# A change to a kernel

A Trainium2 kernel in raw Bass for eight cores. Each change is traced through the code before it is run; then its result is given, and at the end why.

## The inputs

From the reference program:

~~~python
D_MODEL = 1024
BATCH = 4
SEQ = 4096
DEPTH = 1
HEAD_DIM_A = 64
N_HEADS_A = 8
WIDTH_A = N_HEADS_A * HEAD_DIM_A
DILATED_BRANCHES = ((128, 1), (512, 4), (2048, 16))
N_HEADS_B = 8
QK_NOPE_DIM = 64
QK_ROPE_DIM = 32
V_HEAD_DIM = 64
QK_HEAD_DIM_B = QK_NOPE_DIM + QK_ROPE_DIM
Q_LORA_RANK = 768
KV_LORA_RANK = 256
WIDTH_B = N_HEADS_B * V_HEAD_DIM
ROPE_THETA = 10000.0
MIX_WIDTH = WIDTH_A + WIDTH_B
D_FF = 4 * D_MODEL
REL_BUCKETS = 32
REL_MAX_DIST = 2048
Q_BLOCK = 128
EPS = 1e-6
IN_SPLITS = (WIDTH_A, WIDTH_A, WIDTH_A, Q_LORA_RANK, KV_LORA_RANK, QK_ROPE_DIM)
IN_WIDTH = sum(IN_SPLITS)
def setup_inputs(seed: int = 0) -> dict:
    key = jax.random.key(seed)
    ks = jax.random.split(key, 20)
    f32 = jnp.float32
    def nrm(k, shape, fan_in):
        return jax.random.normal(k, shape, f32) * (fan_in ** -0.5)
    def gain(k, n):
        return 1.0 + 0.05 * jax.random.normal(k, (n,), f32)
    x = jax.random.normal(ks[0], (BATCH, SEQ, D_MODEL), f32)
    offset = jax.random.randint(ks[1], (BATCH, 1), 0, 1024, dtype=jnp.int32)
    positions = jnp.arange(SEQ, dtype=jnp.int32)[None, :] + offset
    return {
        "x": x,
        "positions": positions,
        "norm_mix_g": gain(ks[2], D_MODEL),
        "w_in": nrm(ks[3], (D_MODEL, IN_WIDTH), D_MODEL),
        "qnorm_a_g": gain(ks[4], HEAD_DIM_A),
        "knorm_a_g": gain(ks[5], HEAD_DIM_A),
        "rel_bias": 0.5 * jax.random.normal(ks[6], (REL_BUCKETS, N_HEADS_A), f32),
        "cq_norm_g": gain(ks[7], Q_LORA_RANK),
        "ckv_norm_g": gain(ks[8], KV_LORA_RANK),
        "w_uq": nrm(ks[9], (Q_LORA_RANK, N_HEADS_B * QK_HEAD_DIM_B), Q_LORA_RANK),
        "w_ukv": nrm(ks[10], (KV_LORA_RANK, N_HEADS_B * (QK_NOPE_DIM + V_HEAD_DIM)), KV_LORA_RANK),
        "qnorm_b_g": gain(ks[11], QK_HEAD_DIM_B),
        "knorm_b_g": gain(ks[12], QK_HEAD_DIM_B),
        "w_o": nrm(ks[13], (MIX_WIDTH, D_MODEL), MIX_WIDTH),
        "norm_ffn_g": gain(ks[14], D_MODEL),
        "w_ff1": nrm(ks[15], (D_MODEL, D_FF), D_MODEL),
        "w_ff2": nrm(ks[16], (D_FF, D_MODEL), D_FF),
    }
~~~

## The kernel

This version passes the check below. Parts that the changes do not touch are left out, as marked.

~~~python
import math
import contextlib
import numpy as np
import concourse.bass as bass
import concourse.mybir as mybir
from concourse.bass_utils import run_bass_kernel_spmd
F32 = mybir.dt.float32
BF16 = mybir.dt.bfloat16
I32 = mybir.dt.int32
AF = mybir.ActivationFunctionType
ALU = mybir.AluOpType
AXX = mybir.AxisListType.X
S = 4096
D = 1024
NOWN = 2048
EPS = 1e-6
LU = 2304
# ... lines 18 to 24 left out
class Arena:
# ... lines 26 to 34 left out
    def b16(self, n, parts=128):
        off = self.alloc(2 * n)
        return self.ap[0:parts, off // 2: off // 2 + n]
    def f32(self, n, parts=128, dt=F32):
        off = self.alloc(4 * n)
        return self.ap[0:parts, off // 2: off // 2 + 2 * n].bitcast(dt)
# ... lines 41 to 44 left out
    def wait_ge(self, sem, value):
        if value > self.known.get(id(sem), 0):
            self.known[id(sem)] = value
            self.e.wait_ge(sem, value)
def r3(ap, b):
    return ap.rearrange("p (a b) -> p a b", b=b)
class Order:
# ... lines 52 to 57 left out
    def add(self, *step):
        self.steps.append(step)
# ... lines 60 to 71 left out
    def later(self, slots, fn):
        self.due.append((self.slot + slots, fn))
# ... lines 74 to 84 left out
            self.turn()
    def cut(self):
# ... lines 87 to 99 stand in the diff
        return [lambda: x(0), lambda: x(1), lambda: (tr(0), x(2)), lambda: (tr(1), x(3)), lambda: tr(2), lambda: tr(3)]
    def normed(tag, s, t):
        b, u = O.ring("P", PB)
# ... lines 103 to 105 left out
        def stats():
            O.add("st", tag, s, t, b, u, n, O.use(6), O.nth("stg"))
        O.later(2, stats)
    def ck(s, j):
        b, u = O.ring("P", PB)
# ... lines 111 to 161 left out
    def slots(s):
        M = s // 2
# ... lines 164 to 176 left out
        out += [lambda j=j: vb(s, j) for j in range(4)]
        if own:
# ... lines 179 to 184 stand in the diff
    for s in range(8):
        main = slots(s)
# ... lines 187 to 197 left out
def units_a(M):
    out = []
    for i in range(max(0, 4 * M - 8), 4 * M + 4):
        for other in (0, 1):
            if other and i < 4 * M - 7:
                continue
            i0, i1 = max(i, 4 * M), min(i + 8 - other, 4 * M + 3) + 1
            out.append((8 * (i // 4) + 4 * other + i % 4, i0 - 4 * M, i1 - 4 * M, 2 * (i0 - i) + other))
    first = [v for v in out if v[0] == 8 * M]
# ... lines 207 to 213 left out
def order_attention(O, kind, tiles, lag):
    groups = []
    for load, M, h, units in tiles:
        f = O.nth("f")
        for k, unit in enumerate(units):
            groups.append((load, M, h, f, unit, k == 0, k == len(units) - 1))
    g0 = O.so_far("g")
    def score(k):
        load, M, h, f, unit, first, last = groups[k]
        g = O.nth("g")
        if first:
            O.add("ld", load + 1)
        O.add("S", kind, g, load, M, h, unit, first)
    def value(k):
        load, M, h, f, unit, first, last = groups[k]
# ... lines 229 to 240 stand in the diff
            if kind == "a":
                O.add("ma", g0 + k, load, unit)
            elif unit[2]:
                O.add("mb", g0 + k, O.nth("mb"), unit)
        if k >= lag:
            value(k - lag)
        O.turn()
    return O.cut()
def order_ffn(O):
    for i in range(16 + 3):
        if i < 16:
            for half in range(2):
                b, u = O.ring("wo", PB)
                O.add("wo", i, half, b, u)
# ... lines 255 to 268 left out
def build_program():
    nc = bass.Bass("TRN2", target_bir_lowering=False)
    def din(name, shape, dt=F32):
        return nc.dram_tensor(name, list(shape), dt, kind="ExternalInput").ap()
    def scratch(name, shape, dt=BF16):
        return nc.dram_tensor(name, list(shape), dt, kind="Internal").ap()
    xr = din("xr", [S, D])
# ... lines 276 to 291 left out
    out_d = nc.dram_tensor("out", [NOWN, D], F32, kind="ExternalOutput").ap()
    uscr = scratch("uscr", [8, 128, LU])
# ... lines 294 to 300 left out
    h1_d = scratch("h1_d", [NOWN, D], F32)
    rd_d = scratch("rd_d", [32, 1024], F32)
    O = Order()
# ... lines 304 to 311 stand in the diff
        arena_t = es.enter_context(nc.sbuf_tensor("arena", [128, ARENA_BYTES // 2], BF16))
        pairT = [es.enter_context(nc.psum_tensor(f"pp{i}", [128, 1024], F32)) for i in range(4)]
        def sem(name):
            return es.enter_context(nc.semaphore(name))
        pairs = [p[:] for p in pairT]
        ps = [pairs[b // 2][:, (b % 2) * 512:(b % 2) * 512 + 512] for b in range(8)]
        full = [sem(f"full{b}") for b in range(8)]
        free = [sem(f"free{b}") for b in range(8)]
        bar = sem("phase_end")
        con_sp, con_gp, con_ms = sem("con_sp"), sem("con_gp"), sem("con_ms")
        w_ck, w_ka, w_cq, w_ukv_in, w_va, w_uq_in, w_qa = (sem(n) for n in (
            "w_ck", "w_ka", "w_cq", "w_ukv_in", "w_va", "w_uq_in", "w_qa"))
# ... lines 324 to 330 stand in the diff
        ck_ss, ck_ln, ck_rs, kr_raw = sem("ck_ss"), sem("ck_ln"), sem("ck_rs"), sem("kr_raw")
        kr_tmp, kr_rot, krs_out = sem("kr_tmp"), sem("kr_rot"), sem("krs_out")
        stat_free = sem("stat_free")
        kb_sq, kst_done, ssk_ln, rk_done = sem("kb_sq"), sem("kst_done"), sem("ssk_ln"), sem("rk_done")
        va_out = [sem(f"va_out{i}") for i in range(2)]
        vb_out = [sem(f"vb_out{i}") for i in range(2)]
        va_one, vb_one = sem("va_one"), sem("vb_one")
        cq_sq, cqs_done, rq_ln, rq_done = sem("cq_sq"), sem("cqs_done"), sem("rq_ln"), sem("rq_done")
        q_sq, q_tmp, q_rope, q_red, q_ln, q_rs, q_n, qb_out = (sem(n) for n in (
# ... lines 340 to 352 stand in the diff
        o_out = [sem(f"o_out{i}") for i in range(2)]
        A = Arena(arena_t, ARENA_BYTES)
        ident, onesblk, tri = A.b16(128), A.b16(128), A.b16(128)
        gcols = A.f32(32)
        ones1 = A.b16(1)
        gkn, seen = A.f32(1), A.f32(32)
        rkB3 = r3(A.f32(256), 8)
        small = A.f32(16)
        base = A.top
        Wck3 = r3(A.b16(8 * 288), 288)
        Wka3, Wva3, Wqa3 = (r3(A.b16(8 * 512), 512) for _ in range(3))
# ... lines 364 to 370 stand in the diff
        lnv = A.f32(512)
        rstd = [A.f32(512) for _ in range(2)]
# ... lines 373 to 375 left out
        junk_c, junk_r = A.b16(256), A.f32(32)
        ckt3 = r3(A.b16(4 * 256), 256)
        ckT3 = r3(A.b16(2 * 512), 512)
        krw3, krt3 = r3(A.f32(128), 32), r3(A.f32(128), 32)
        krm3 = r3(A.f32(128), 32)
        krr3 = r3(A.b16(128), 32)
        krs = A.b16(512)
        sqk = [A.b16(512) for _ in range(2)]
# ... lines 384 to 386 left out
        VbS = [A.b16(8 * 4 * 65).rearrange("p (h n d) -> p h n d", h=8, n=4, d=65) for _ in range(2)]
        cq3, sqc3 = r3(A.b16(6 * 512), 512), r3(A.b16(6 * 512), 512)
# ... lines 389 to 395 left out
        qn3 = [r3(A.b16(768), 96) for _ in range(2)]
        QbS3 = r3(A.b16(8 * 512, parts=96), 512)
        grow = A.f32(64)
        invf_row = A.f32(16)
        end_p = A.top
# ... lines 401 to 408 stand in the diff
        sin_tm, cos_tm = st.f32(512), st.f32(512)
        pti, ptf = st.f32(32, dt=I32), st.f32(32)
        assert st.top <= trig_end
        A.top = base
        mixA3 = r3(A.b16(4 * 2048), 2048)
        mixB3 = r3(A.b16(4 * 2048), 2048)
        mix_end = A.top
        W13 = r3(A.b16(8 * 4096), 4096)
        Wo = A.b16(8 * 1024)
        Wo3 = r3(Wo, 1024)
        w1_end = A.top
        KV = []
# ... lines 421 to 427 stand in the diff
        rcp = [A.f32(8) for _ in range(2)]
        PA = []
        A.top = mix_end
        for i in range(2):
            PA.append(dict(TT=r3(A.b16(2 * NTT), NTT), K=A.b16(S), Q=A.b16(NOWN), V=r3(A.b16(32 * 130), 130)))
        assert A.top <= w1_end
        A.top = w1_end
        W2lo3, W2hi3 = r3(A.b16(24 * 1024), 1024), r3(Wo, 1024)
        hnT4 = A.b16(4 * 8 * 512).rearrange("p (c k t) -> p c k t", c=4, k=8, t=512)
# ... lines 437 to 442 stand in the diff
        def pe_p(q, e):
            for t in plan_p:
                k = t[0]
                if k == "tt":
                    _, h, n, b, u = t
                    w = min(512, LU - n * 512)
# ... lines 449 to 453 left out
                elif k == "tr":
                    _, n, b, u = t
                    q.wait_ge(con_gp, 48)
                    q.wait_ge(xs_done, n + 1)
                    q.wait_ge(free[b], u)
                    pst = ps[b].bitcast(BF16)
                    for kk in range(8):
                        mm = e.transpose(pst[:, kk * 128:(kk + 1) * 128], xs_p[n % 2][:, kk * 128:(kk + 1) * 128], ident)
                    mm.then_inc(full[b], 1)
                elif k == "ck":
# ... lines 464 to 467 left out
                    for kk in range(8):
                        mm = e.matmul(ps[b][:, 0:288], lhsT=xnT3[s % 2][:, kk, j * 128:(j + 1) * 128], rhs=Wck3[:, kk, :],
                                      start=(kk == 0), stop=(kk == 7))
                    mm.then_inc(full[b], 1)
                elif k == "pj":
# ... lines 473 to 477 left out
                    W = Wka3 if tag == "ka" else Wqa3
                    for kk in range(8):
                        mm = e.matmul(ps[b], lhsT=W[:, kk, ft * 128:(ft + 1) * 128], rhs=xnT3[s % 2][:, kk, :],
# ... lines 481 to 488 left out
                elif k == "va":
# ... lines 490 to 492 left out
                    for kk in range(8):
                        mm = e.matmul(ps[b], lhsT=xnT3[s % 2][:, kk, j * 128:(j + 1) * 128], rhs=Wva3[:, kk, :],
                                      start=(kk == 0), stop=(kk == 7))
                    mm.then_inc(full[b], 1)
                elif k == "cq":
# ... lines 498 to 500 left out
                    for kk in range(8):
                        mm = e.matmul(ps[b], lhsT=Wcq3[:, kk, ft * 128:(ft + 1) * 128], rhs=xnT3[0][:, kk, :],
# ... lines 503 to 515 left out
                elif k == "krt":
# ... lines 517 to 520 left out
                    for j in range(4):
                        mm = e.transpose(pst[0:32, j * 128:(j + 1) * 128], krr3[:, j, :], ident)
                    mm.then_inc(full[b], 1)
                elif k == "kb":
# ... lines 525 to 528 left out
                    for kk in range(2):
                        mm = e.matmul(ps[b], lhsT=Wuk3[:, kk, ft * 128:(ft + 1) * 128], rhs=ckT3[:, kk, :],
                                      start=(kk == 0), stop=(kk == 1))
                    mm.then_inc(full[b], 1)
                elif k == "kst":
# ... lines 534 to 537 left out
                    for j in range(4):
                        mm = e.matmul(ps[7][:, j * 8 + 2 * ft:j * 8 + 2 * ft + 2], lhsT=sqk[n % 2][:, j * 128:(j + 1) * 128],
                                      rhs=onesblk[:, 0:128:64], start=True, stop=True)
                    mm.then_inc(kst_done, 1)
                elif k == "cqs":
# ... lines 543 to 545 left out
                    for j in range(4):
                        for ft in range(6):
                            mm = e.matmul(ps[7][:, j:j + 1], lhsT=sqc3[:, ft, j * 128:(j + 1) * 128], rhs=ones1,
                                          start=(ft == 0), stop=(ft == 5))
                    mm.then_inc(cqs_done, 1)
                elif k == "vb":
                    _, s, j, b, u = t
                    q.wait_ge(free[b], u)
                    for kk in range(2):
                        mm = e.matmul(ps[b], lhsT=ckT3[:, kk, j * 128:(j + 1) * 128], rhs=Wuv3[:, kk, :],
                                      start=(kk == 0), stop=(kk == 1))
                    mm.then_inc(full[b], 1)
                elif k == "qb":
# ... lines 559 to 562 left out
                    for b, u, c0, c1 in ((b1, u1, 0, 480), (b2, u2, 480, 768)):
                        q.wait_ge(free[b], u)
                        for kk in range(6):
                            mm = e.matmul(ps[b][:, 0:c1 - c0], lhsT=cq3[:, kk, j * 128:(j + 1) * 128],
                                          rhs=Wuq3[:, kk, c0:c1], start=(kk == 0), stop=(kk == 5))
                        mm.then_inc(full[b], 1)
                elif k == "qtr":
# ... lines 570 to 574 left out
                    for h in range(8):
                        mm = e.transpose(pst[0:96, h * 128:(h + 1) * 128], qn3[w % 2][:, h, :], ident)
                    mm.then_inc(full[b], 1)
        def pe_attention(q, e, plan):
            for t in plan:
                k = t[0]
                if k == "S":
# ... lines 582 to 621 stand in the diff
                                          rhs=pf[:, lo * 128:hi * 128], start=first, stop=stop)
                    mm.then_inc(pv_done, 1)
        def pe_c(q, e):
            for t in plan_c:
                k = t[0]
                if k == "wo":
                    _, i, half, b, u = t
                    q.wait_ge(wo_in, 32)
                    q.wait_ge(free[b], u)
                    for f in range(8):
                        mixed = (mixA3 if f < 4 else mixB3)[:, f % 4, i * 128:(i + 1) * 128]
                        mm = e.matmul(ps[b], lhsT=mixed, rhs=Wo3[:, f, half * 512:(half + 1) * 512],
                                      start=(f == 0), stop=(f == 7))
                    mm.then_inc(full[b], 1)
                elif k == "htr":
                    _, i, b, u = t
                    q.wait_ge(hs_done, i + 1)
                    q.wait_ge(free[b], u)
                    pst = ps[b].bitcast(BF16)
                    for kk in range(8):
                        mm = e.transpose(pst[:, kk * 128:(kk + 1) * 128], xs_c[i % 2][:, kk * 128:(kk + 1) * 128], ident)
                    mm.then_inc(full[b], 1)
                elif k == "up":
# ... lines 645 to 649 left out
                    for kk in range(8):
                        mm = e.matmul(ps[b], lhsT=W13[:, kk, f * 128:(f + 1) * 128], rhs=hnT4[:, c, kk, :],
                                      start=(kk == 0), stop=(kk == 7))
                    mm.then_inc(full[b], 1)
                elif k == "dn":
                    _, c, j, half, b, u = t
                    q.wait_ge(free[b], u)
                    for f in range(32):
# ... lines 658 to 660 left out
                        mm = e.matmul(ps[b], lhsT=hid3[:, f, j * 128:(j + 1) * 128],
                                      rhs=(W2lo3[:, f, :] if f < 24 else W2hi3[:, f - 24, :])[:, half * 512:(half + 1) * 512],
                                      start=(f == 0), stop=(f == 31))
                    mm.then_inc(full[b], 1)
        def act_p(q, e):
# ... lines 666 to 670 left out
            for t in plan_p:
                k = t[0]
                if k == "tt" and t[2] % 2 == 1:
                    _, h, n, b, u = t
                    q.wait_ge(full[b], u + 1)
                    if h >= 2:
                        q.wait_ge(ust_out[h % 2], 16 * (h // 2))
# ... lines 678 to 688 stand in the diff
                    q.wait_ge(x_ss, n + 1)
                    e.activation(out=ln, in_=ss, func=AF.Ln, scale=1.0 / 1024.0, bias=EPS).then_inc(x_ln, 1)
                    q.wait_ge(x_ln, n + 1)
                    e.activation(out=rs, in_=ln, func=AF.Exp, scale=-0.5).then_inc(x_rs, 1)
                elif k == "sq":
# ... lines 694 to 697 left out
                    e.activation(out=sq_p[n % 2], in_=ps[b], func=AF.Square).then_inc(sq_done, 1)
                elif k == "st":
# ... lines 700 to 707 left out
                elif k == "ck":
# ... lines 709 to 712 left out
                    e.activation(out=junk_c, in_=ps[b][:, 0:256], func=AF.Square, accum_out=ssc[:, n:n + 1]).then_inc(ck_ss, 1)
# ... lines 714 to 769 left out
        def act_attention(q, e, plan):
            for t in plan:
# ... lines 772 to 787 stand in the diff
                if t[0] == "hx":
                    i = t[1]
                    ss, ln, rs = (small[:, 4 * (i % 2) + v:4 * (i % 2) + v + 1] for v in range(3))
                    q.wait_ge(free[wo_bank[i, 1][0]], wo_bank[i, 1][1] + 1)
# ... lines 792 to 798 stand in the diff
                    e.activation(out=rs, in_=ln, func=AF.Exp, scale=-0.5).then_inc(h_rs, 1)
                elif t[0] == "up":
# ... lines 801 to 807 left out
        def dve_trig(q, e):
            at = [0]
            def done(i):
# ... lines 811 to 832 left out
        def dve_p(q, e):
# ... lines 834 to 853 left out
            for t in plan_p:
# ... lines 855 to 898 left out
                elif k == "ctr":
# ... lines 900 to 904 left out
                    for kk in range(2):
                        half = e.tensor_scalar(out=ckT3[:, kk, :], in0=pst[:, kk * 512:(kk + 1) * 512],
# ... lines 907 to 937 left out
                elif k == "qn":
# ... lines 939 to 943 left out
                    e.tensor_tensor(out=qn3[w % 2], in0=qf3[w % 3], in1=rqh.unsqueeze(2).to_broadcast([128, 8, 96]),
                                    op=ALU.mult).then_inc(q_n, 1)
# ... lines 946 to 950 left out
        def dve_attention(q, e, plan):
            for t in plan:
                k = t[0]
                if k == "ma":
                    _, g, load, unit = t
                    n, i0, i1, dist = unit
                    ni = i1 - i0
                    q.wait_ge(e_done, g + 1)
# ... lines 959 to 976 stand in the diff
            for t in plan_c:
                k = t[0]
# ... lines 979 to 986 stand in the diff
                    c, j = i // 4, i % 4
                    q.wait_ge(full[b], u + 1)
                    g3 = gcols[:, G_FFN:G_FFN + 8].unsqueeze(2).to_broadcast([128, 8, 128])
                    e.tensor_tensor(out=hnT4[:, c, :, j * 128:(j + 1) * 128], in0=r3(ps[b].bitcast(BF16), 128), in1=g3,
                                    op=ALU.mult).then_inc(free[b], 1)
                elif k == "up":
# ... lines 993 to 1000 left out
                    e.tensor_tensor(out=hid3[:, f, :], in0=rl[n % 2], in1=rl[n % 2], op=ALU.mult).then_inc(hid_done, 1)
                elif k == "dn":
                    _, c, j, half, b, u = t
# ... lines 1004 to 1006 left out
                    hs = h1t[n % 2][:, half * 512:(half + 1) * 512]
                    e.tensor_tensor(out=hs, in0=ps[b], in1=hs, op=ALU.add).then_inc(free[b], 1)
        def gp_p(q, e):
# ... lines 1010 to 1012 left out
            def w_cols(W3, c0, c1, done):
                e.dma_start(out=W3, in_=w_in[:, c0:c1].rearrange("(k p) c -> p k c", p=128)).then_inc(done, 16)
# ... lines 1015 to 1025 left out
            for t in plan_p:
                k = t[0]
# ... lines 1028 to 1034 stand in the diff
                    n0 = 4 * s
                    q.wait_ge(tab_done, 23)
# ... lines 1037 to 1040 left out
                    e.tensor_tensor(out=krm3, in0=krw3, in1=CAk3[:, n0:n0 + 4, :], op=ALU.mult).then_inc(kr_tmp, 1)
                    e.tensor_tensor(out=krt3[:, :, 0:16], in0=krw3[:, :, 16:32], in1=SBk3[:, n0:n0 + 4, 0:16],
                                    op=ALU.mult).then_inc(kr_tmp, 1)
                    e.tensor_tensor(out=krt3[:, :, 16:32], in0=krw3[:, :, 0:16], in1=SBk3[:, n0:n0 + 4, 16:32],
                                    op=ALU.mult).then_inc(kr_tmp, 1)
# ... lines 1046 to 1059 left out
                elif k == "qb":
# ... lines 1061 to 1066 left out
                    e.tensor_tensor(out=qsq3[w % 2], in0=qf, in1=qf, op=ALU.mult).then_inc(q_sq, 1)
# ... lines 1068 to 1071 left out
                    e.tensor_tensor(out=qm3, in0=qf[:, :, 64:96], in1=ca, op=ALU.mult).then_inc(q_tmp, 1)
                    e.tensor_tensor(out=qt3[:, :, 0:16], in0=qf[:, :, 80:96], in1=sa, op=ALU.mult).then_inc(q_tmp, 1)
                    e.tensor_tensor(out=qt3[:, :, 16:32], in0=qf[:, :, 64:80], in1=sb, op=ALU.mult).then_inc(q_tmp, 1)
                    q.wait_ge(q_tmp, 3 * w + 3)
                    q.wait_ge(q_sq, w + 1)
                    e.tensor_tensor(out=qf[:, :, 64:96], in0=qm3, in1=qt3, op=ALU.add).then_inc(q_rope, 1)
            q.wait_ge(con_gp, 48)
# ... lines 1079 to 1087 stand in the diff
                if kind == "a":
                    dst = mixA3[half * 64:half * 64 + 64, h, M * 512:(M + 1) * 512]
                else:
                    dst = mixB3[(h % 2) * 64:(h % 2) * 64 + 64, h // 2, M * 1024 + half * 512:M * 1024 + (half + 1) * 512]
                q.wait_ge(fm_done, 2 * f + half)
                e.tensor_tensor(out=dst, in0=osb[f % 3][0:64, hc], in1=rbc[f % 2][:, hc], op=ALU.mult).then_inc(fm_done, 1)
# ... lines 1094 to 1100 stand in the diff
                            in_=w_o[:, g * 512:(g + 1) * 512].rearrange("(k p) c -> p k c", p=128)).then_inc(wo_in, 16)
# ... lines 1102 to 1135 stand in the diff
            for dst, src in ((pti, postm_d), (invf_row, invf_d), (gcols, gcols_d), (grow, grow_d)):
                e.dma_start(out=dst, in_=src).then_inc(con_sp, 16)
# ... lines 1138 to 1147 stand in the diff
                        q.wait_ge(free[bb], uu + 1)
                    e.dma_start(out=uscr[h], in_=ust[h % 2]).then_inc(ust_out[h % 2], 16)
                elif k == "st":
# ... lines 1151 to 1188 left out
        def load_tile(q, e, load):
            d = ld_in[load % 2]
            if load < 4:
                P = PA[load % 2]
                e.dma_start(out=P["Q"], in_=qa_d[load]).then_inc(d, 16)
                e.dma_start(out=P["K"], in_=ka_d[load]).then_inc(d, 16)
                for hd in range(2):
                    h = 2 * load + hd
                    e.dma_start(out=P["TT"][:, hd, :],
                                in_=bass.AP(uscr.tensor, h * 128 * LU + 127, [[LU - 1, 128], [1, NTT]])).then_inc(d, 16)
                e.dma_start(out=P["V"], in_=va_d[load]).then_inc(d, 16)
            else:
                M, h = (load - 4) // 8, (load - 4) % 8
                P = KV[load % 2]
                nb = 16 * (M + 1)
                r0 = (h % 2) * 64
                e.dma_start(out=P["Q"], in_=qb_d[h][:, M * 1024:(M + 1) * 1024]).then_inc(d, 16)
                e.dma_start(out=P["K"][0:64, 0:nb * 128], in_=kb_d[h // 2][r0:r0 + 64, 0:nb * 128]).then_inc(d, 16)
                e.dma_start(out=P["K"][64:96, 0:nb * 128], in_=kr_d[:, 0:nb * 128]).then_inc(d, 16)
                e.dma_start(out=P["V"][:, 0:nb, :], in_=vb_d[h][:, 0:nb, :]).then_inc(d, 16)
        def sp_attention(q, e, plan, loads):
            for t in plan:
                k = t[0]
                if k == "ld" and t[1] in loads:
                    load = t[1]
                    if load in (2, 3) or load >= 6:
                        q.wait_ge(pv_done, load_end[load - 2] + 1)
                    if load not in loaded:
                        loaded.add(load)
                        load_tile(q, e, load)
                elif k == "oc":
# ... lines 1220 to 1226 stand in the diff
                    e.dma_start(out=rd_d[f].rearrange("(p c) -> p c", c=8), in_=rcp[f % 2]).then_inc(rd_out, 16)
                    q.wait_ge(rd_out, 16 * (f + 1))
                    q.wait_ge(fm_done, 2 * (f - 1))
                    e.dma_start(out=rbc[f % 2], in_=bass.AP(rd_d.tensor, f * 1024, [[0, 64], [1, 1024]])).then_inc(rb_bc[f % 2], 16)
        loaded = set()
        def sp_a(q, e):
            loaded.add(0)
            load_tile(q, e, 0)
            sp_attention(q, e, plan_a, (1, 2, 3, 4))
        def sp_b(q, e):
            sp_attention(q, e, plan_b, tuple(range(5, 20)))
        def sp_c(q, e):
            for t in plan_c:
# ... lines 1240 to 1261 stand in the diff
                elif k == "os":
                    _, c, j = t
                    n = 4 * c + j
                    for half in range(2):
                        q.wait_ge(free[dn_bank[c, j, half][0]], dn_bank[c, j, half][1] + 1)
                    e.dma_start(out=out_d[n * 128:(n + 1) * 128, :], in_=h1t[n % 2]).then_inc(o_out[n % 2], 16)
# ... lines 1268 to 1270 left out
        every = plan_p + plan_a + plan_b + plan_c
        xT_bank = {t[1]: t[2:4] for t in every if t[0] == "tr"}
        cq_bank = {t[1:3]: t[3:5] for t in every if t[0] == "cq"}
        st_use = {t[6]: t[7] for t in every if t[0] == "st"}
# ... lines 1275 to 1336 left out
    mult = ((oc <= 128).astype(np.float32) + ((oc % 4 == 0) & (oc <= 512)).astype(np.float32)
            + ((oc % 16 == 0) & (oc <= 2048)).astype(np.float32))
    oh = np.zeros((32, LU), np.float32)
    oh[t5_bucket(oc), x] = mult * valid
    tri = (np.arange(128)[None, :] >= np.arange(128)[:, None]).astype(np.float32)
# ... lines 1342 to 1344 left out
    for M in range(4):
# ... lines 1346 to 1366 left out
    oh, tri = static_consts()
# ... lines 1368 to 1381 left out
        m.update(xr=np.concatenate([zx if k < 0 else xb[k] for k in order]),
                 pos_tm=np.ascontiguousarray(np.stack([zp if k < 0 else pb[k] for k in order], axis=1)),
                 seen=np.ascontiguousarray(np.tile(np.array([k >= 0 for k in order], f32)[None, :], (128, 1))))
# ... lines 1385 to 1401 left out
~~~

## The check

Each version is built for the chip and then run in the instruction-level simulator with its race detector on. The run must end, and the outputs must be finite and agree with the reference within bounds. A version can fail by a data race, a semaphore race, a deadlock, NaN or inf, wrong values, a read of memory that it has not written, or a refusal by the build. The simulator fills memory that was never written with NaN and refuses most reads of bytes that still belong to an earlier tile. The race detector takes semaphore waits and drains, with what follows from them, as order. Queue order serves between TensorE's matmuls and transposes, except in the row-tile case below; on another engine it does not order a compute instruction's write after an earlier compute instruction's read, whatever the distance. It also counts as data races, when nothing orders them, two engines on one PSUM bank and 32-partition quadrant, reads included; two matmuls from different row tiles of one tiling mode into one bank and quadrant; and two Pool instructions in which different Q7 cores both read or both write the same 16 partitions, the cores being counted from each operand's start partition. A wait on an engine's compute instruction covers its earlier compute instructions. Most reads of SBUF or PSUM bytes last written under another tensor's name are refused, padding included.

## Change 1, to the kernel above

~~~diff
--- before.py
+++ after.py
@@ -87,13 +87,18 @@
         self.settle()
         done, self.steps = self.steps, []
         return done
+SP3 = (0, 1, 3)
 PB = (0, 1, 2, 3)
 TB = (4, 5)
 def order_proj(O):
+    def norm_and_next(n):
+        O.add("xn", n)
+        if n + 5 < 32:
+            O.add("xl", n + 5)
     def rows(s):
         def x(j):
             O.add("x", 4 * s + j)
-            O.later(2, lambda: O.add("xn", 4 * s + j))
+            O.later(2, lambda: norm_and_next(4 * s + j))
         def tr(j):
             b, u = O.ring("T", TB)
             O.add("tr", 4 * s + j, b, u)
@@ -179,6 +184,8 @@
             for j in range(4):
                 out += [lambda j=j: qb(M, j), lambda j=j: normed("qa", s, j)]
         return out
+    for n in range(5):
+        O.add("xl", n)
     for fn in rows(0):
         fn()
         O.turn()
@@ -229,12 +236,13 @@
         O.add("PV", kind, g0 + k, load, M, h, f, unit, first, last, O.so_far("mb"))
         if last:
             O.add("oc", kind, f, g0 + k)
-            O.later(4, lambda: O.add("rc", f))
-            O.later(8, lambda: O.add("fm", kind, f, M, h))
+            O.later(10, lambda: O.add("rc", f))
+            O.later(18, lambda: O.add("fm", kind, f, M, h))
     score(0)
+    score(1)
     for k in range(len(groups) + lag):
-        if k + 1 < len(groups):
-            score(k + 1)
+        if k + 2 < len(groups):
+            score(k + 2)
         if k < len(groups):
             load, M, h, f, unit, first, last = groups[k]
             O.add("E", kind, g0 + k, h, unit)
@@ -304,8 +312,8 @@
     plan_p = order_proj(O)
     tiles_a = [(4 * 0 + p, M, p, units_a(M)) for p in range(4) for M in range(4)]
     tiles_b = [(4 + 8 * M + h, M, h, units_b(M)) for M in range(2) for h in range(8)]
-    plan_a = order_attention(O, "a", tiles_a, 2)
-    plan_b = order_attention(O, "b", tiles_b, 2)
+    plan_a = order_attention(O, "a", tiles_a, 3)
+    plan_b = order_attention(O, "b", tiles_b, 3)
     plan_c = order_ffn(O)
     NSTG = 6
     with contextlib.ExitStack() as es:
@@ -324,7 +332,7 @@
         rb_in, oh_in, rb_exp, eb_done = sem("rb_in"), sem("oh_in"), sem("rb_exp"), sem("eb_done")
         ust_out, tt_dve, tt_act = [sem(f"ust_out{i}") for i in range(2)], sem("tt_dve"), sem("tt_act")
         prep, trig_done, tab_done = sem("prep"), sem("trig_done"), sem("tab_done")
-        x_in = [sem(f"x_in{i}") for i in range(3)]
+        x_in = [sem(f"x_in{i}") for i in range(5)]
         x_ss, x_ln, x_rs, xs_done = sem("x_ss"), sem("x_ln"), sem("x_rs"), sem("xs_done")
         sq_done, rs_done = sem("sq_done"), sem("rs_done")
         stg_out = [sem(f"stg_out{i}") for i in range(NSTG)]
@@ -340,13 +348,13 @@
             "q_sq", "q_tmp", "q_rope", "q_red", "q_ln", "q_rs", "q_n", "qb_out"))
         ld_in = [sem(f"ld_in{i}") for i in range(2)]
         s_full, e_done, ma_done, mb_done, pv_done = sem("s_full"), sem("e_done"), sem("ma_done"), sem("mb_done"), sem("pv_done")
-        oc_done, den_in, rc_done, rd_out, fm_done = sem("oc_done"), sem("den_in"), sem("rc_done"), sem("rd_out"), sem("fm_done")
+        oc_done, den_in, rc_done, rd_out, fm_done = sem("oc_done"), [sem(f"den_in{i}") for i in range(2)], sem("rc_done"), sem("rd_out"), sem("fm_done")
         rb_bc = [sem(f"rb_bc{i}") for i in range(2)]
         w1_in = [sem(f"w1_in{g}") for g in range(8)]
         w2_in = [sem(f"w2_in{g}") for g in range(8)]
         wo_in = sem("wo_in")
-        hx_in = [sem(f"hx_in{i}") for i in range(2)]
-        hs_out = [sem(f"hs_out{i}") for i in range(2)]
+        hx_in = [sem(f"hx_in{i}") for i in range(6)]
+        hs_out = [sem(f"hs_out{i}") for i in range(6)]
         h_ss, h_ln, h_rs, hs_done = sem("h_ss"), sem("h_ln"), sem("h_rs"), sem("hs_done")
         hid_done = sem("hid_done")
         ho_in = [sem(f"ho_in{i}") for i in range(2)]
@@ -364,7 +372,7 @@
         Wcq3 = r3(A.b16(8 * 768), 768)
         Wuk3, Wuv3 = r3(A.b16(2 * 512), 512), r3(A.b16(2 * 512), 512)
         Wuq3 = r3(A.b16(6 * 768), 768)
-        xbuf = [A.f32(1024) for _ in range(3)]
+        xbuf = [A.f32(1024) for _ in range(5)]
         xs_p = [A.b16(1024) for _ in range(2)]
         xnT3 = [r3(A.b16(8 * 512), 512) for _ in range(2)]
         sq_p = [A.b16(512) for _ in range(2)]
@@ -401,8 +409,8 @@
         st = Arena(arena_t, ARENA_BYTES)
         st.top = end_p
         relb, eb = st.f32(8, parts=32), st.b16(8 * 128, parts=32)
+        ust = [st.b16(LU) for _ in range(2)]
         oh = st.b16(LU, parts=32)
-        ust = [st.b16(LU) for _ in range(2)]
         st.top = trig_at
         ang, nf, rr, tt_ = st.f32(512), st.f32(512), st.f32(512), st.f32(512)
         posi = tt_.bitcast(I32)
@@ -421,7 +429,7 @@
         for i in range(2):
             KV.append(dict(K=A.b16(S, parts=96), Q=A.b16(1024, parts=96),
                            V=r3(A.b16(32 * 65), 65)))
-        pb3 = [r3(A.b16(1024), 512) for _ in range(4)]
+        pb3 = [r3(A.b16(1024), 512) for _ in range(6)]
         osb = [A.f32(1024, parts=65) for _ in range(3)]
         rbc = [A.f32(1024, parts=64) for _ in range(2)]
         den = [A.f32(8) for _ in range(2)]
@@ -437,6 +445,8 @@
         xs_c = [A.b16(1024) for _ in range(2)]
         h1t = [A.f32(1024) for _ in range(2)]
         rl = [t.bitcast(F32) for t in xs_c]
+        late = W2lo3[:, 16:24, :].rearrange("p a b -> p (a b)").bitcast(F32)
+        wt = h1t + [late[:, i * 1024:(i + 1) * 1024] for i in range(4)]
         A.top = base
         hid3 = r3(A.b16(32 * 512), 512)
         assert A.top <= mix_end
@@ -582,40 +592,40 @@
                     _, kind, g, load, M, h, unit, first = t
                     if first:
                         q.wait_ge(ld_in[load % 2], ld_need[load])
-                    q.wait_ge(e_done, g - 1)
+                    q.wait_ge(e_done, g - 2)
                     if kind == "a":
                         n, i0, i1, _ = unit
                         P = PA[load % 2]
                         for hd in range(2):
                             rows = slice(hd * 64, hd * 64 + 64)
-                            mm = e.matmul(pairs[g % 2][:, hd * 512 + i0 * 128:hd * 512 + i1 * 128],
+                            mm = e.matmul(pairs[SP3[g % 3]][:, hd * 512 + i0 * 128:hd * 512 + i1 * 128],
                                           lhsT=P["K"][rows, n * 128:(n + 1) * 128],
                                           rhs=P["Q"][rows, M * 512 + i0 * 128:M * 512 + i1 * 128], start=True, stop=True)
                     else:
                         n, i0, _ = unit
                         P = KV[load % 2]
                         for lo, hi in halves(i0):
-                            mm = e.matmul(pairs[g % 2][:, lo * 128:hi * 128], lhsT=P["K"][:, n * 128:(n + 1) * 128],
+                            mm = e.matmul(pairs[SP3[g % 3]][:, lo * 128:hi * 128], lhsT=P["K"][:, n * 128:(n + 1) * 128],
                                           rhs=P["Q"][:, lo * 128:hi * 128], start=True, stop=True)
                     mm.then_inc(s_full, 1)
                 elif k == "PV":
                     _, kind, g, load, M, h, f, unit, first, last, masks = t
                     if first:
-                        q.wait_ge(oc_done, f - 1)
-                    ot = pairs[2 + f % 2]
+                        q.wait_ge(oc_done, f)
+                    ot = pairs[2]
                     if kind == "a":
                         q.wait_ge(ma_done, g + 1)
                         n, i0, i1, _ = unit
                         for hd in range(2):
                             mm = e.matmul(ot[0:65, hd * 512 + i0 * 128:hd * 512 + i1 * 128],
                                           lhsT=PA[load % 2]["V"][:, n, hd * 65:(hd + 1) * 65],
-                                          rhs=pb3[g % 4][:, hd, i0 * 128:i1 * 128], start=first, stop=last)
+                                          rhs=pb3[g % 6][:, hd, i0 * 128:i1 * 128], start=first, stop=last)
                     else:
                         q.wait_ge(e_done, g + 1)
                         n, i0, _ = unit
                         if unit[2]:
                             q.wait_ge(mb_done, mask_of[g] + 1)
-                        pf = pb3[g % 4].rearrange("p a b -> p (a b)")
+                        pf = pb3[g % 6].rearrange("p a b -> p (a b)")
                         for lo, hi in halves(i0):
                             stop = last or (lo < 4 and n == lo_last[M])
                             mm = e.matmul(ot[0:65, lo * 128:hi * 128], lhsT=KV[load % 2]["V"][:, n, :],
@@ -678,11 +688,11 @@
                     e.activation(out=ust[h % 2][:, n * 512:(n + 1) * 512], in_=ps[b], func=AF.Copy).then_inc(free[b], 1)
                 elif k == "x":
                     n = t[1]
-                    q.wait_ge(x_in[n % 3], 16 * (n // 3 + 1))
+                    q.wait_ge(x_in[n % 5], 16 * (n // 5 + 1))
                     if n >= 2:
                         q.wait_ge(full[xT_bank[n - 2][0]], xT_bank[n - 2][1] + 1)
                     q.wait_ge(xs_done, n - 1)
-                    e.activation(out=xs_p[n % 2], in_=xbuf[n % 3], func=AF.Square, accum_out=small[:, 4 * (n % 2):4 * (n % 2) + 1]).then_inc(x_ss, 1)
+                    e.activation(out=xs_p[n % 2], in_=xbuf[n % 5], func=AF.Square, accum_out=small[:, 4 * (n % 2):4 * (n % 2) + 1]).then_inc(x_ss, 1)
                 elif k == "xn":
                     n = t[1]
                     ss, ln, rs = (small[:, 4 * (n % 2) + i:4 * (n % 2) + i + 1] for i in range(3))
@@ -772,16 +782,16 @@
                 if t[0] == "E":
                     _, kind, g, h, unit = t
                     q.wait_ge(s_full, g + 1)
-                    q.wait_ge(pv_done, g - 3)
+                    q.wait_ge(pv_done, g - 5)
                     if kind == "a":
                         n, i0, i1, _ = unit
                         cols = slice(i0 * 128, i1 * 128)
-                        e.activation(out=pb3[g % 4][:, :, cols], in_=r3(pairs[g % 2], 512)[:, :, cols],
+                        e.activation(out=pb3[g % 6][:, :, cols], in_=r3(pairs[SP3[g % 3]], 512)[:, :, cols],
                                      func=AF.Exp, scale=SCALE_A).then_inc(e_done, 1)
                     else:
                         n, i0, _ = unit
-                        pf = pb3[g % 4].rearrange("p a b -> p (a b)")
-                        e.activation(out=pf[:, i0 * 128:1024], in_=pairs[g % 2][:, i0 * 128:1024],
+                        pf = pb3[g % 6].rearrange("p a b -> p (a b)")
+                        e.activation(out=pf[:, i0 * 128:1024], in_=pairs[SP3[g % 3]][:, i0 * 128:1024],
                                      func=AF.Exp, scale=rkB3[:, n, h:h + 1]).then_inc(e_done, 1)
         def act_c(q, e):
             for t in plan_c:
@@ -792,7 +802,7 @@
                     if i >= 2:
                         q.wait_ge(full[htr_bank[i - 2][0]], htr_bank[i - 2][1] + 1)
                         q.wait_ge(hs_done, i - 1)
-                    e.activation(out=xs_c[i % 2], in_=h1t[i % 2], func=AF.Square, accum_out=ss).then_inc(h_ss, 1)
+                    e.activation(out=xs_c[i % 2], in_=wt[i % 6], func=AF.Square, accum_out=ss).then_inc(h_ss, 1)
                     q.wait_ge(h_ss, i + 1)
                     e.activation(out=ln, in_=ss, func=AF.Ln, scale=1.0 / 1024.0, bias=EPS).then_inc(h_ln, 1)
                     q.wait_ge(h_ln, i + 1)
@@ -959,18 +969,25 @@
                     q.wait_ge(ld_in[load % 2], ld_need[load])
                     t0 = PA[load % 2]["TT"][:, 0, dist * 128:dist * 128 + 128]
                     ttv = bass.AP(t0.tensor, t0.offset, [list(t0.ap[0]), [NTT, 2], [256, ni], [1, 128]])
-                    p0 = pb3[g % 4][:, 0, i0 * 128:i0 * 128 + 128]
+                    p0 = pb3[g % 6][:, 0, i0 * 128:i0 * 128 + 128]
                     pv4 = bass.AP(p0.tensor, p0.offset, [list(p0.ap[0]), [512, 2], [128, ni], [1, 128]])
                     e.tensor_tensor(out=pv4, in0=pv4, in1=ttv, op=ALU.mult).then_inc(ma_done, 1)
+                elif k == "mb":
+                    _, g, m, unit = t
+                    i0 = unit[1]
+                    pv = pb3[g % 6].rearrange("p a b -> p (a b)")[:, i0 * 128:(i0 + 1) * 128]
+                    q.wait_ge(e_done, g + 1)
+                    e.tensor_tensor(out=pv, in0=pv, in1=tri, op=ALU.mult).then_inc(mb_done, 1)
                 elif k == "oc":
                     _, kind, f, g = t
                     q.wait_ge(pv_done, g + 1)
                     q.wait_ge(fm_done, 2 * (f - 2))
-                    q.wait_ge(den_in, 16 * (f - 2))
-                    e.tensor_copy(out=osb[f % 3], in_=pairs[2 + f % 2][0:65, :]).then_inc(oc_done, 1)
+                    if f >= 3:
+                        q.wait_ge(den_in[(f - 3) % 2], 16 * ((f - 3) // 2 + 1))
+                    e.tensor_copy(out=osb[f % 3], in_=pairs[2][0:65, :]).then_inc(oc_done, 1)
                 elif k == "rc":
                     f = t[1]
-                    q.wait_ge(den_in, 16 * (f + 1))
+                    q.wait_ge(den_in[f % 2], 16 * (f // 2 + 1))
                     q.wait_ge(rd_out, 16 * (f - 1))
                     e.reciprocal(out=rcp[f % 2], in_=den[f % 2]).then_inc(rc_done, 1)
         def dve_c(q, e):
@@ -979,8 +996,8 @@
                 if k == "wo":
                     _, i, half, b, u = t
                     q.wait_ge(full[b], u + 1)
-                    q.wait_ge(hx_in[i % 2], 16 * (i // 2 + 1))
-                    hs = h1t[i % 2][:, half * 512:(half + 1) * 512]
+                    q.wait_ge(hx_in[i % 6], 16 * (i // 6 + 1))
+                    hs = wt[i % 6][:, half * 512:(half + 1) * 512]
                     e.tensor_tensor(out=hs, in0=ps[b], in1=hs, op=ALU.add).then_inc(free[b], 1)
                 elif k == "htr":
                     _, i, b, u = t
@@ -1028,7 +1045,7 @@
                 if k == "xn":
                     n = t[1]
                     q.wait_ge(x_rs, n + 1)
-                    e.tensor_scalar(out=xs_p[n % 2], in0=xbuf[n % 3], scalar1=small[:, 4 * (n % 2) + 2:4 * (n % 2) + 3],
+                    e.tensor_scalar(out=xs_p[n % 2], in0=xbuf[n % 5], scalar1=small[:, 4 * (n % 2) + 2:4 * (n % 2) + 3],
                                     scalar2=1.0, op0=ALU.mult, op1=ALU.mult).then_inc(xs_done, 1)
                 elif k == "krope":
                     s = t[1]
@@ -1079,9 +1096,8 @@
             q.wait_ge(oh_in, 16)
             for done, v in ((w_ck, 16), (w_ka, 16), (w_cq, 16), (w_ukv_in, 64), (w_va, 16), (w_uq_in, 16), (w_qa, 16)):
                 q.wait_ge(done, v)
-        def gp_finish(q, e, t, masks):
+        def gp_finish(q, e, t):
             _, kind, f, M, h = t
-            q.wait_ge(mb_done, masks)
             q.wait_ge(rb_bc[f % 2], 16 * (f // 2 + 1))
             for half in range(2):
                 hc = slice(half * 512, (half + 1) * 512)
@@ -1094,7 +1110,7 @@
         def gp_a(q, e):
             for t in plan_a:
                 if t[0] == "fm":
-                    gp_finish(q, e, t, 0)
+                    gp_finish(q, e, t)
         def gp_b(q, e):
             for g in range(2):
                 e.dma_start(out=Wo3[:, :, g * 512:(g + 1) * 512],
@@ -1102,34 +1118,27 @@
             for g in range(8):
                 e.dma_start(out=W13[:, :, g * 512:(g + 1) * 512],
                             in_=w_ff1[:, g * 512:(g + 1) * 512].rearrange("(k p) c -> p k c", p=128)).then_inc(w1_in[g], 16)
-            done, masks = 32, 0
             for t in plan_b:
-                if t[0] == "mb":
-                    _, g, m, unit = t
-                    masks = m + 1
-                    q.wait_ge(fm_done, done)
-                    i0 = unit[1]
-                    pv = pb3[g % 4].rearrange("p a b -> p (a b)")[:, i0 * 128:(i0 + 1) * 128]
-                    q.wait_ge(e_done, g + 1)
-                    e.tensor_tensor(out=pv, in0=pv, in1=tri, op=ALU.mult).then_inc(mb_done, 1)
-                elif t[0] == "fm":
-                    gp_finish(q, e, t, masks)
-                    done += 2
+                if t[0] == "fm":
+                    gp_finish(q, e, t)
         def gp_c(q, e):
             def w2(g):
                 dst = W2lo3[:, g * 4:(g + 1) * 4, :] if g < 6 else W2hi3[:, g * 4 - 24:g * 4 - 20, :]
                 e.dma_start(out=dst, in_=w_ff2[g * 512:(g + 1) * 512, :].rearrange("(f p) c -> p f c", p=128)).then_inc(w2_in[g], 16)
-            for g in range(6):
+            for g in range(4):
                 w2(g)
             for t in plan_c:
                 if t[0] == "hx":
                     i = t[1]
                     q.wait_ge(h_rs, i + 1)
-                    e.tensor_scalar(out=xs_c[i % 2], in0=h1t[i % 2], scalar1=small[:, 4 * (i % 2) + 2:4 * (i % 2) + 3],
+                    e.tensor_scalar(out=xs_c[i % 2], in0=wt[i % 6], scalar1=small[:, 4 * (i % 2) + 2:4 * (i % 2) + 3],
                                     scalar2=1.0, op0=ALU.mult, op1=ALU.mult).then_inc(hs_done, 1)
             for half in range(2):
                 q.wait_ge(full[wo_bank[15, half][0]], wo_bank[15, half][1] + 1)
-            for g in (6, 7):
+            for i in range(6):
+                q.wait_ge(hs_out[i], 16 * len(range(i, 16, 6)))
+            q.wait_ge(hs_done, 16)
+            for g in range(4, 8):
                 w2(g)
         def sp_p(q, e):
             e.dma_start(out=relb, in_=relb_d).then_inc(rb_in, 16)
@@ -1138,10 +1147,10 @@
             e.dma_start(out=seen, in_=seen_d).then_inc(con_sp, 16)
             for t in plan_p:
                 k = t[0]
-                if k == "x":
+                if k == "xl":
                     n = t[1]
-                    q.wait_ge(xs_done, n - 2)
-                    e.dma_start(out=xbuf[n % 3], in_=xr[n * 128:(n + 1) * 128, :]).then_inc(x_in[n % 3], 16)
+                    q.wait_ge(xs_done, n - 4)
+                    e.dma_start(out=xbuf[n % 5], in_=xr[n * 128:(n + 1) * 128, :]).then_inc(x_in[n % 5], 16)
                 elif k == "tt" and t[2] == 4:
                     _, h, n, b, u = t
                     for bb, uu in tt_use[h]:
@@ -1220,7 +1229,7 @@
                     _, kind, f, g = t
                     q.wait_ge(oc_done, f + 1)
                     q.wait_ge(rc_done, f - 1)
-                    e.dma_start(out=den[f % 2], in_=osb[f % 3][64:65, :]).then_inc(den_in, 16)
+                    e.dma_start(out=den[f % 2], in_=osb[f % 3][64:65, :]).then_inc(den_in[f % 2], 16)
                 elif k == "rc":
                     f = t[1]
                     q.wait_ge(rc_done, f + 1)
@@ -1240,22 +1249,23 @@
                 k = t[0]
                 if k == "hx":
                     i = t[1]
-                    for v in (0, 1) if i == 0 else (i + 1,):
+                    for v in range(5) if i == 0 else (i + 4,):
                         if v < 16:
-                            if v >= 2:
-                                q.wait_ge(hs_out[v % 2], 16 * (v // 2))
-                                q.wait_ge(hs_done, v - 1)
+                            if v >= 6:
+                                q.wait_ge(hs_out[v % 6], 16 * (v // 6))
+                                q.wait_ge(hs_done, v - 5)
                             row = (v // 4) * 1024 + (v % 4) * 128
-                            e.dma_start(out=h1t[v % 2], in_=xr[row:row + 128, :]).then_inc(hx_in[v % 2], 16)
+                            e.dma_start(out=wt[v % 6], in_=xr[row:row + 128, :]).then_inc(hx_in[v % 6], 16)
                     q.wait_ge(free[wo_bank[i, 0][0]], wo_bank[i, 0][1] + 1)
                     q.wait_ge(free[wo_bank[i, 1][0]], wo_bank[i, 1][1] + 1)
-                    e.dma_start(out=h1_d[i * 128:(i + 1) * 128, :], in_=h1t[i % 2]).then_inc(hs_out[i % 2], 16)
+                    e.dma_start(out=h1_d[i * 128:(i + 1) * 128, :], in_=wt[i % 6]).then_inc(hs_out[i % 6], 16)
                 elif k == "dn" and t[3] == 0:
                     _, c, j, half, b, u = t
                     n = 4 * c + j
                     for v in (0, 1) if n == 0 else (n + 1,):
                         if v < 16:
-                            q.wait_ge(hs_out[v % 2], 128)
+                            for i in range(6):
+                                q.wait_ge(hs_out[i], 16 * len(range(i, 16, 6)))
                             q.wait_ge(hs_done, 16)
                             q.wait_ge(o_out[v % 2], 16 * (v // 2))
                             e.dma_start(out=h1t[v % 2], in_=h1_d[v * 128:(v + 1) * 128, :]).then_inc(ho_in[v % 2], 16)
~~~

### Trace

**Step 1. Hunks in order.**
- `SP3=(0,1,3)`; new plan steps `xl`, five up front and `xl(n+5)` right after `xn(n)`.
- `order_attention`: rc delayed 10 slots, fm 18; scores run two ahead; lag is 3.
- Semaphores: `x_in` x5, `den_in` x2, `hx_in` and `hs_out` x6.
- `xbuf` has 5 buffers; `ust` and `oh` swap places; `pb3` has 6 buffers; `late` gives four f32 tiles over W2lo3 rows 16..23, and `wt` is `h1t` plus these four.
- S/E/PV: S rotates over pairs 0,1,3; PV uses pair 2 only; the waits move.
- ACT x and hx take the new indices.
- DVE: ma/oc/rc re-indexed; `mb` is new here; wo uses `wt`.
- Pool: mb and the `masks` wait are removed; w2 groups 4 and 5 move late.
- SP: xl, den, hx and dn loads change.

**Step 2. xbuf ring.** Is slot n%5 free when `xl(n)` loads it? SP does `q.wait_ge(xs_done, n - 4)`. For n=5 that is 1, so Pool's xn(0) has finished; it waited `x_rs` 1, which follows ACT's Square of xbuf[0]. For n=31 the wait is 27, xn(26), the same slot 1. ACT waits `x_in[n % 5]` for `16*(n//5+1)`: n=0 gives 16, n=17 gives 64 on x_in[2] (loads 2,7,12,17), n=31 gives 112 on x_in[1] (1,6,...,31 is seven loads). Load n+5 is issued only after load n was waited on, so each semaphore has one load in flight.

Can SP stall for ever? xl(n) follows xn(n-5) in the plan. ACT's x(n) already waits `xs_done` n-1, that is xn(n-2), so xn(n-5) must come before x(n) anyway. `if n + 5 < 32` ends at n=26, giving load 31. All 32 loads exist.

**Step 3. P-phase space and the swap.** xbuf adds 8192 bytes. `ARENA_BYTES` and several allocations are left out, so the total cannot be formed. The printed phase C already reaches roughly 211,000 bytes: w1_end near 116,800, plus W2lo 49,152, hnT4 32,768, xs_c 4,096 and h1t 8,192. The P list that can be read, with guesses for the gaps, lands some thousands below. A small risk remains. Swapping `ust` and `oh` changes addresses only; both lie above `end_p`. The place of `trig_at` is left out.

**Step 4. S and E ring.** Could S(g) overwrite a pair still being read? S(g) uses SP3[g%3], last used by g-3. `q.wait_ge(e_done, g - 2)` means E(g-3) is complete. For g=3 this is e_done 1, E(0). Pair 3 is banks 6 and 7, and ps[7] belonged to projections, before the phase end. For kind a the two heads are different row tiles but write different banks (`hd * 512`), so the row-tile collision the Trainium skill describes does not arise.

E(g) writes pb3[g%6], last read by PV(g-6). `pv_done, g - 5` covers it, and PV(g-6) had waited `ma_done` or `mb_done`, so DVE's in-place write is ordered too.

**Step 5. Single output pair.** PV of a new f writes pair 2 after `oc_done, f`, that is oc(f-1). DVE's oc waits `pv_done, g + 1` and reads `pairs[2][0:65]`. So PE writes and DVE reads of banks 4 and 5 never overlap, and S never touches those banks.

**Step 6. Does the deeper pipeline lock up?** Iteration k emits S(k+2), E(k), ma or mb(k), PV(k-3), oc. S(k+2) needs E(k-1); E(k) needs PV(k-6), from iteration k-3; PV(k-3) needs mask k-3 and oc of the prior tile, at iteration k-1 or earlier. All point backwards.

SP's `ld(L)` stands at first(L-1)-2 and waits the last PV of L-2, five iterations later in the plan, so SP blocks there. Does that PV need an SP step behind the block? It needs oc(f-1), which needs den DMA f-4 and fm(f-4), and, since the tile's late masks stand behind it on DVE, rc(f-1), which waits for den DMA f-1 and `rd_out` 16*(f-2). In a 16-unit B tile ending at e, oc is at e+3, rc at e+13, and the next blocking ld at e+15; older ones are earlier. In A, load L-2 ends with a 23-unit tile (M=3: 12 plus 11), farther still. The block clears.

**Step 7. Delayed rc and fm.** The shortest tile is M=0 in A with 8 units. fm(f) comes at +18 and rc(f+1) at 8+10=18 or later, so due times stay in append order. SP's rc(f) waits `fm_done, 2*(f-1)`, that is fm(f-2), at oc(f-2)+18; two consecutive tiles take at least 24 slots, so it precedes. oc(f) waits fm(f-3), three tiles back. `settle` is left out; its printed tail runs `turn`, and `cut` calls it before taking the steps.

**Step 8. den_in by parity.** den DMA f waits `rc_done, f - 1`, so rc(f-2) has waited the previous count on that semaphore. f=4: rc waits den_in[0] >= 48, from f=0,2,4. For osb[f%3], oc(f) waits den_in[(f-3)%2]: f=3 gives den_in[0] >= 16, f=5 gives den_in[0] >= 32. Those are the counts for f-3.

**Step 9. mb on VectorE.** Operands `pv` and `tri` are bf16 SBUF [128,128], both from partition 0, so the two-quadrant hang does not apply. `tri` was loaded in phase P, before two phase ends. `e_done, g + 1` orders it behind E, and PV waits `mask_of[g] + 1`. The removed Pool waits (`masks`, `done`) kept mb apart from fm among the Q7 cores; with mb gone, Pool runs only fm, each behind `fm_done, 2*f + half`. Nothing else relied on the removed waits.

**Step 10. Phase C ring.** `late` is 8*1024 bf16 = 4096 f32, four tiles of 1024. SP at i=0 loads 0..4, at i=1 load 5, at i=2 load 6 after `hs_out[0] >= 16` and `hs_done >= 1`. The last, v=15 at i=11, waits hs_out[3] >= 32 (rows 3 and 9) and hs_done 10. Slot v%6's store was issued at hx(v-6), before hx(v-4). DVE waits `hx_in[i%6]` for `16*(i//6+1)`: i=15 gives 48, loads 3,9,15. Stores wait both free counts, so DVE's adds have landed.

**Step 11. W2 over late.** Groups 4 and 5 fill rows 16..23. Pool first waits every `hs_out[i]` at 48,48,48,48,32,32 and `hs_done` 16. Stores are finished, Pool's reads too, and ACT's Squares precede through h_rs. h1t reloads in dn carry the same waits. SP's stores do not depend on W2, so no cycle forms.

**Step 12. late over phase B buffers.** late spans w1_end+32768..49152, where pb3 (from +28800) and osb sit; h1t lay above them. Does SP begin phase C only after B? The barrier code is left out. sp_a's first load writes PA over phase P weights, so SP must already be held at a phase end, and `phase_end` is one semaphore for that.

**Step 13. Forecast.** No fault is found in the printed lines. The riskiest new access is the hx load into `late`; the phase end opens it and `hs_out`/`hs_done` before `w2(4)` close it. The unseen arena total is the remaining doubt. The version is expected to pass.

Verdict before the run: it passes the check (chance of passing: 87 in 100).

### Result

The version passed the check. It also gave the right result on a Trainium2 chip.

## Why change 1 passed

A near version failed with a semaphore race:

~~~text
SemaphoreRace: DVE (I-13911) waits for semaphore $193 den_in >= 64, which can be met by SP (I-16195) (incremented it to 64) and also by SP (I-16197) (incremented it to 80): on hardware the wait may pass after either.
~~~

From that version to this one:

~~~diff
--- before.py
+++ after.py
@@ -349,5 +349,5 @@
         ld_in = [sem(f"ld_in{i}") for i in range(2)]
         s_full, e_done, ma_done, mb_done, pv_done = sem("s_full"), sem("e_done"), sem("ma_done"), sem("mb_done"), sem("pv_done")
-        oc_done, den_in, rc_done, rd_out, fm_done = sem("oc_done"), sem("den_in"), sem("rc_done"), sem("rd_out"), sem("fm_done")
+        oc_done, den_in, rc_done, rd_out, fm_done = sem("oc_done"), [sem(f"den_in{i}") for i in range(2)], sem("rc_done"), sem("rd_out"), sem("fm_done")
         rb_bc = [sem(f"rb_bc{i}") for i in range(2)]
         w1_in = [sem(f"w1_in{g}") for g in range(8)]
@@ -983,9 +983,10 @@
                     q.wait_ge(pv_done, g + 1)
                     q.wait_ge(fm_done, 2 * (f - 2))
-                    q.wait_ge(den_in, 16 * (f - 2))
+                    if f >= 3:
+                        q.wait_ge(den_in[(f - 3) % 2], 16 * ((f - 3) // 2 + 1))
                     e.tensor_copy(out=osb[f % 3], in_=pairs[2][0:65, :]).then_inc(oc_done, 1)
                 elif k == "rc":
                     f = t[1]
-                    q.wait_ge(den_in, 16 * (f + 1))
+                    q.wait_ge(den_in[f % 2], 16 * (f // 2 + 1))
                     q.wait_ge(rd_out, 16 * (f - 1))
                     e.reciprocal(out=rcp[f % 2], in_=den[f % 2]).then_inc(rc_done, 1)
@@ -1137,4 +1138,5 @@
             for i in range(6):
                 q.wait_ge(hs_out[i], 16 * len(range(i, 16, 6)))
+            q.wait_ge(hs_done, 16)
             for g in range(4, 8):
                 w2(g)
@@ -1228,5 +1230,5 @@
                     q.wait_ge(oc_done, f + 1)
                     q.wait_ge(rc_done, f - 1)
-                    e.dma_start(out=den[f % 2], in_=osb[f % 3][64:65, :]).then_inc(den_in, 16)
+                    e.dma_start(out=den[f % 2], in_=osb[f % 3][64:65, :]).then_inc(den_in[f % 2], 16)
                 elif k == "rc":
                     f = t[1]
~~~

The near version broke at the denominator copy. With `O.later(10, lambda: O.add("rc", f))`, `rc` comes ten slots after `oc`, but f=4 is an M=0 tile of kind "a", with 8 units. So `oc(4)` precedes `rc(3)`, and SP's copy for f=4 needs only `oc_done` 5 and `rc_done` 3, that is `rc(2)`.

With one `den_in`, `rc(3)` waits for 16*(3+1) = 64 while copy 4 can raise the count to 80. Those are the message's numbers, and its DVE wait is `rc(3)`: the only other DVE wait for 64 is that of `oc(6)`, which comes later, so the wrapper's `known` test would not emit it again. In the kernel before the change `rc` came 4 slots after its `oc`, before the next `oc` on DVE, so copy f+1 could not start until `rc(f)` had waited.

`[sem(f"den_in{i}") for i in range(2)]` keeps it right. Copy f+2, next on the same semaphore, stays behind `q.wait_ge(rc_done, f - 1)`, which for it means `rc(f)` is done. Copy f+1 counts elsewhere. The `oc` wait for f-3 repeats a value DVE already waited for in `rc(f-3)`, so within a phase the wrapper's `known` test emits nothing. The other line that differs, `q.wait_ge(hs_done, 16)` in `gp_c`, does not touch `den_in` and has no part in this fault; it holds the late W2 loads behind Pool's own reads of `wt`.

The rule comes from the message; the Trainium skill's DMA page agrees: two DMAs in flight need two semaphores where a wait counts only the first, since the later one's early increments can fill the count.

The trace in hindsight. The forecast was right. Step 8 decided it: copy f is held behind `rc(f-2)`, so each semaphore has one copy in flight. It did not note that `oc(4)` overtakes `rc(3)`, which is why the split is needed. Step 6 is false in "five iterations later": ld(L) stands at e-1 and the last PV of L-2 at e+3, four iterations. Its "16-unit B tile" rested on left-out lines, as did the arena sum of step 3 and the phase barrier of step 12. The pass settles that the build found space and that the check met no deadlock. Step 13 ranked the load into `late` as riskiest; the near run shows `den_in` as a real one.

To carry over. When a change delays a consumer's wait past the producer's next DMA, check that this DMA counts on another semaphore, or is held until the increments that the wait counts have landed, and that the next one on the same semaphore is held until the wait has passed or those increments have landed.
